# A change to a kernel

A Trainium2 kernel in raw Bass. Each change is traced through the code before it is run; then its result is given, and at the end why.

## The inputs

From the reference program:

~~~python
D_MODEL = 1024
BATCH = 1
SEQ = 256
DEPTH = 2
ATTN_WIDTH = D_MODEL // 2
RNN_WIDTH = D_MODEL - ATTN_WIDTH
DIFF_HEAD_DIM = 64
N_DIFF_HEADS = ATTN_WIDTH // (2 * DIFF_HEAD_DIM)
V_HEAD_DIM = 2 * DIFF_HEAD_DIM
ROT_DIM = DIFF_HEAD_DIM // 4
ROPE_THETA = 500000.0
LRU_BLOCK = 64
N_LRU_BLOCKS = RNN_WIDTH // LRU_BLOCK
CONV_WIDTH = 4
LRU_C = 8.0
D_FF = 4 * D_MODEL
PLE_DIM = 256
Q_BLOCK = 128
EPS = 1e-6
IN_WIDTH = 3 * ATTN_WIDTH + 2 * RNN_WIDTH
DEPTH_2 = 4
N_MIXERS = 3
N_A = (DEPTH_2 + 2) // 3
N_B = (DEPTH_2 + 1) // 3
N_C = DEPTH_2 // 3
N_HEADS = 16
HEAD_DIM = D_MODEL // N_HEADS
D_FF_2 = ((8 * D_MODEL // 3 + 127) // 128) * 128
ROT_DIM_2 = HEAD_DIM // 4
NEG = -1e30
MOBA_BLOCK = 256
MOBA_TOPK = 3
MOBA_Q_CHUNK = 32
MLA_Q_RANK = 384
MLA_KV_RANK = 256
MLA_NOPE = 64
MLA_ROPE = 32
MLA_V = 64
MLA_IN = MLA_Q_RANK + MLA_KV_RANK + MLA_ROPE
_drawn_inputs = setup_inputs
def setup_inputs(seed=0):
    out = dict(first_inputs(seed))
    for name, value in second_inputs(seed + 1).items():
        if name != "x":
            out[name + "_2"] = value
    return out
def setup_inputs(seed=0):
    import zlib
    import numpy as np
    out = dict(_drawn_inputs(seed))
    spreads = {}
    factors = {'lam_q': 3.231,
     'b_gate_a': 8.0,
     'b_gate_x': 8.0,
     'g_ple': 6.744,
     'norm_ffn1_2': 4.065,
     'norm_ffn2_2': 4.866,
     'mla_q_norm_2': 8.0,
     'mla_kv_norm_2': 8.0,
     'final_norm_2': 2.783}
    for name, (base, spread) in spreads.items():
        noise = np.random.default_rng([zlib.crc32(name.encode()), seed]).standard_normal(out[name].shape)
        drawn = base * np.exp(spread * noise) if base else spread * noise
        out[name] = __import__('jax').numpy.asarray(drawn.astype(out[name].dtype))
    for name, factor in factors.items():
        out[name] = (out[name] * factor).astype(out[name].dtype)
    return out
~~~

## The kernel

This version passes the check below. Parts that the changes do not touch are left out, as marked.

~~~python
import math
from contextlib import ExitStack
import numpy as np
import concourse.bass as bass
from concourse import mybir
P = 128
SEQ, D = 256, 1024
TT = SEQ // P
KT = D // P
CH = 2048
RAW, SPLIT = 6, 3
DEPTH_A, DEPTH_B = 2, 4
# ... lines 13 to 16 left out
HEADS, HD = 16, 64
MLA_QR, MLA_KVR, MLA_ROPE = 384, 256, 32
MLA_HD = HD + MLA_ROPE
# ... lines 20 to 24 left out
MIXERS = ["stick", "moba", "mla", "stick"]
# ... lines 26 to 28 left out
CHUNKS_MIX_B = {"stick": 16, "moba": 16, "mla": 12}
# ... lines 30 to 34 left out
C_ID, C_ROT, C_FOLD, C_TRI, C_ALL, C_STRICT, C_CAUSNEG, C_STRNEG = [i * P for i in range(8)]
C_COSM, C_SINM, C_TURN = [8 * P + i * SEQ for i in range(3)]
# ... lines 37 to 48 left out
    def sig(self, name, key, by=1):
        sem = self.sem(name)
        self.count[name] += by
        assert (name, key) not in self.marks, (name, key)
        self.marks[name, key] = self.count[name]
        return sem, by
    def when(self, name, key):
        return self.sem(name), 1 if self.known is None else self.known[name, key]
# ... lines 57 to 69 left out
def write(nc, known, stream, x, pT, positions, gains, gains_T, lam_qk, lru_cols, gates, consts, out):
# ... lines 71 to 74 left out
    with ctx:
        def sb(name, shape, dt=f32):
            return ctx.enter_context(nc.sbuf_tensor(name, shape, dt))
        S = Signals(known, lambda name: ctx.enter_context(nc.semaphore(name)))
        sig, when = S.sig, S.when
        raw = sb("raw", [P, RAW, CH])
        w_hi = sb("w_hi", [P, SPLIT, CH], f32r)
        w_lo = sb("w_lo", [P, SPLIT, CH], f32r)
        h = sb("h", [P, TT, D])
        xn = sb("xn", [P, TT, D])
        xT = sb("xT", [P, KT, 2, SEQ], f32r)
        cat = sb("cat", [P, KT, 2, SEQ], f32r)
        big = sb("big", [P, 10256])
        gain = sb("gain", [P, D])
        gain_T = sb("gain_T", [P, N_NORMS + 1, KT])
        rb_diag = sb("rb_diag", [P, 2 * SEQ])
        rb, diag = rb_diag[:, 0:SEQ], rb_diag[:, SEQ:2 * SEQ]
        cst = sb("cst", [P, C_END])
        ropeA = sb("ropeA", [P, 2, SEQ])
        small = sb("small", [P, 256])
        lru_par = sb("lru_par", [P, DEPTH_A, L_END])
        bfc = sb("bfc", [P, 4, P], bf16)
        acc = ctx.enter_context(nc.psum_tensor("acc", [P, 4, 512], f32))
        tb = ctx.enter_context(nc.psum_tensor("tb", [P, 4, 512], f32))
        ident, rot, fold = cst[:, C_ID:C_ID + P], cst[:, C_ROT:C_ROT + P], cst[:, C_FOLD:C_FOLD + P]
        tri, every, strict = cst[:, C_TRI:C_TRI + P], cst[:, C_ALL:C_ALL + P], cst[:, C_STRICT:C_STRICT + P]
        ident_b, causal_b, strict_b = bfc[:, 0, :], bfc[:, 1, :], bfc[:, 2, :]
        def cut(at, *shape):
            n = int(np.prod(shape))
            v = big[:, at:at + n]
            if len(shape) == 2:
                return v.rearrange("p (a b) -> p a b", a=shape[0])
            if len(shape) == 3:
                return v.rearrange("p (a b c) -> p a b c", a=shape[0], b=shape[1])
            return v
        f_act, f_hid, f_gate, f_up, f_bg, f_bu, f_sum = [cut(512 * i, 512) for i in range(7)]
        def two(ap):
            return ap.rearrange("p (a t) -> p a t", a=2)
        hid = cat[:, 0:6, :, :].rearrange("p (s f) a t -> p s f a t", s=3)
        a_q, a_k = cut(0, 4, SEQ), cut(1024, 4, SEQ)
        a_v = cut(2048, TT, 512)
        a_gr, a_xc, a_r, a_i, a_a, a_th = [cut(3072 + 1024 * i, 4, SEQ) for i in range(6)]
        a_x = cut(9216, 4, SEQ + 3)
        a_bd = xn[:, 0, :].rearrange("p (m f) -> p m f", m=8)
        a_o = cut(5120, TT, 512)
        a_dump = cut(7168, 8, P)
        rb_cos, rb_sin = a_x[:, 0, 3:3 + SEQ], diag
# ... lines 122 to 128 stand in the diff
        probs = flat_xn[:, 0:4 * CAUSAL].rearrange("p (s c) -> p s c", s=4)
        att_T = flat_xn[:, 4 * CAUSAL:4 * CAUSAL + 512]
        s_e = [flat_xn[:, 2 * CAUSAL * i:2 * CAUSAL * (i + 1)].rearrange("p (a b) -> p a b", a=2) for i in range(2)]
        l_pT = [att_T[:, 0:CAUSAL], rb_diag[:, 0:CAUSAL]]
        ss, ms, rms, r0, r1, r2, rstd = [small[:, 2 * i:2 * i + 2] for i in range(7)]
        mx, nmx, sm, rs = [small[:, 16 + 32 * i:48 + 32 * i].rearrange("p (m t) -> p m t", t=2) for i in range(4)]
        lam = small[:, 144:146]
        sp8, sp8n = small[:, 146:154], small[:, 154:162]
        t8a, t8b = small[:, 162:170], small[:, 170:178]
        s8 = [small[:, 178 + 8 * i:186 + 8 * i] for i in range(6)]
        cf = small[:, 226:228]
        first_rstd, ss2 = small[:, 238:240], small[:, 240:242]
        row_scale = small[:, 236:238]
        dots = small[:, 228:232]
        dexp = small[:, 232:236]
        def split_hi(act, c, j=0, i=0):
            k = c + j
            if isinstance(i, int) and k + RAW * i >= N_CHUNKS:
                return
            act.wait_ge(raw_full[k % RAW], 16 * (k // RAW + 1) + 16 * i)
            if k >= SPLIT:
                act.wait_ge(chunk_used, k - SPLIT + 1 + RAW * i)
            act.activation(w_hi[:, k % SPLIT, :], raw[:, k % RAW, :], ACT.Copy).then_inc(hi_done, 1)
        def split_lo(dve, c, j=0, i=0):
            k = c + j
            if isinstance(i, int) and k + RAW * i >= N_CHUNKS:
                return
            dve.wait_ge(hi_done, k + 1 + RAW * i)
            dve.tensor_tensor(w_lo[:, k % SPLIT, :], raw[:, k % RAW, :], w_hi[:, k % SPLIT, :],
                              ALU.subtract).then_inc(lo_done, 1)
        def pool_lo(pool, k):
            pool.wait_ge(hi_done, k + 1)
            pool.wait_ge(lo_done, k)
            pool.tensor_tensor(w_lo[:, k % SPLIT, :], raw[:, k % RAW, :], w_hi[:, k % SPLIT, :],
                               ALU.subtract).then_inc(lo_done, 1)
        def used(eng, k, i=0):
            eng.wait_ge(chunk_used, k + 1 + RAW * i)
        def columns_by_steps(pe, c, dst, tiles, kts, width, i=0, src=None, m=P, after=None):
            src = xT if src is None else src
            pe.wait_ge(lo_done, c + 1 + RAW * i)
            s = c % SPLIT
            order = [(f, kt) for f in range(tiles) for kt in range(kts)]
            if after is not None:
                order.sort(key=lambda step: step[1])
            for f, kt in order:
                at = kt * width + f * m
                hi, lo = w_hi[:, s, at:at + m], w_lo[:, s, at:at + m]
# ... lines 176 to 219 left out
        def h_ready(eng, n, t, half):
            eng.wait_ge(*when("h_new", (n, t, half)))
# ... lines 222 to 246 left out
        def norm_act(act, n):
            for b in range(4):
# ... lines 249 to 252 left out
                last.then_inc(*sig("x_hi", (n, b)))
        def factor_act(act, n):
            for t in range(TT):
                h_ready(act, n, t, 0)
                h_ready(act, n, t, 1)
                to = xn[:, t, :] if n != BRIDGE + 1 else cut(4096 + D * t, D)
                act.activation(to, h[:, t, :], ACT.Square, accum_out=ss[:, t:t + 1]).then_inc(*sig("sumsq", (n, t)))
            if n == BRIDGE + 1:
                for t in range(TT):
                    act.wait_ge(*when("gained", t))
                    act.activation(cut(4096 + D * (2 + t), D), xn[:, t, :], ACT.Square,
# ... lines 264 to 272 left out
        def spread(pe, n, to=tb[:, 3, 0:SEQ]):
# ... lines 274 to 287 left out
        def x_low(dve, n, b):
            dve.wait_ge(*when("x_hi", (n, b)))
# ... lines 290 to 360 left out
        def repeat(eng, turns, last_phase, body, at=0):
            apart = 1 if last_phase else 0
            with eng.Fori(at, turns - apart) as i:
# ... lines 364 to 369 left out
        def up(pe, c, banks, i=0, after=None):
# ... lines 371 to 375 left out
            for f, kt in order:
                at = kt * SEQ + f * P
                hi, lo = w_hi[:, s, at:at + P], w_lo[:, s, at:at + P]
# ... lines 379 to 407 left out
        def mlp_act(act, l, c, n):
            base = HT[("mlp", l)]
            def low(k, j, i=0):
# ... lines 411 to 413 left out
                act.activation(two(f_bu), up_part(k or None, 0, 1), ACT.Copy).then_inc(hid_b, 1)
            def hidden(k, i=0):
                act.wait_ge(hid_t, base + 1 + k + 3 * i)
                act.activation(hid[:, k % 3, :, 0, :], two(f_hid), ACT.Copy).then_inc(hid_hi, 1)
# ... lines 418 to 426 left out
        def mlp_dve(dve, l, c, n):
            base, bb = HT[("mlp", l)], BB[("mlp", l)]
            def hidden(k, j, i=0):
                used(dve, c + j, i)
                dve.wait_ge(hid_b, bb + 1 + k + 3 * i)
                dve.tensor_tensor(two(f_up), up_part(k or None, 0, 0), two(f_bu), ALU.add).then_inc(hid_v, 1)
# ... lines 433 to 437 left out
                dve.tensor_tensor(hid[:, k % 3, :, 1, :], two(f_hid), hid[:, k % 3, :, 0, :],
# ... lines 439 to 469 left out
        def ffn_act(act, f, c, n):
            base, bg = HT[("ffn", f)], BG[("ffn", f)]
            def low_gate(k, j, i=0):
# ... lines 473 to 475 left out
                act.activation(two(f_bg), up_part(k or None, 0, 1), ACT.Copy).then_inc(hid_b, 1)
# ... lines 477 to 479 left out
            def low_up(k, j, i=0):
# ... lines 481 to 483 left out
                act.activation(two(f_bu), up_part(k, 1, 1), ACT.Copy).then_inc(hid_b, 1)
            def hidden(k, i=0):
                act.wait_ge(hid_t, base + 1 + k + 2 * i)
                act.activation(hid[:, k % 2, :, 0, :], two(f_hid), ACT.Copy).then_inc(hid_hi, 1)
# ... lines 488 to 504 left out
        def ffn_dve(dve, f, c, n):
            base, bg, bb = HT[("ffn", f)], BG[("ffn", f)], BB[("ffn", f)]
            def gate_sum(k, j, i=0):
                used(dve, c + j, i)
                dve.wait_ge(hid_b, bb + 1 + 2 * k + 4 * i)
                dve.tensor_tensor(two(f_sum), up_part(k or None, 0, 0), two(f_bg), ALU.add).then_inc(hid_p, 1)
            def gate(k, i=0):
# ... lines 512 to 514 left out
                by_rb(dve, two(f_gate), two(f_sum), n, k == 0).then_inc(hid_u, 1)
            def up_sum(k, j, i=0):
                used(dve, c + j, i)
                dve.wait_ge(hid_b, bb + 2 + 2 * k + 4 * i)
                dve.tensor_tensor(two(f_up), up_part(k, 1, 0), two(f_bu), ALU.add).then_inc(hid_v, 1)
# ... lines 520 to 525 left out
            def hidden_lo(k, i=0):
                dve.wait_ge(hid_hi, base + 1 + k + 2 * i)
                dve.tensor_tensor(hid[:, k % 2, :, 1, :], two(f_hid), hid[:, k % 2, :, 0, :],
# ... lines 529 to 554 left out
        at = [0, 0, 0]
        for kind, l, c, n in PHASES:
            if kind in ("mlp", "ffn"):
                HT[kind, l], BG[kind, l], BB[kind, l] = at
                at[0] += PAIRS_A if kind == "mlp" else PAIRS_B
                at[1] += 0 if kind == "mlp" else PAIRS_B
                at[2] += PAIRS_A if kind == "mlp" else 2 * PAIRS_B
# ... lines 562 to 603 left out
        def heads_out(pe, i, m, v, w):
            g, at = m // 2, SEQ * (m % 2)
            if m % 2 == 0 and g >= 2:
                pe.wait_ge(*when("cat_lo", (i, g - 2)))
            o = [acc[HD * u:HD * u + HD, head_bank(g), at:at + SEQ] for u in range(2)]
            for u in range(2):
                hd = 2 * m + u
                pe.matmul(o[u], v[:, 0, hd * HD:(hd + 1) * HD], w(u)[:, 0:SEQ], start=True, stop=True)
            for u in range(2):
                hd = 2 * m + u
                last = pe.matmul(o[u][:, P:SEQ], v[:, 1, hd * HD:(hd + 1) * HD], w(u)[:, SEQ:CAUSAL], start=False,
                                 stop=True, skip_group_check=True)
            last.then_inc(*sig("head_out", (i, m)))
        def cat_hi(act, i, g):
            act.wait_ge(*when("head_out", (i, 2 * g + 1)))
            act.activation(cat[:, 2 * g:2 * g + 2, 0, :], two(acc[:, head_bank(g), :]), ACT.Copy).then_inc(*sig("cat_hi", (i, g)))
        def cat_lo(dve, i, g):
            dve.wait_ge(*when("cat_hi", (i, g)))
            dve.tensor_tensor(cat[:, 2 * g:2 * g + 2, 1, :], two(acc[:, head_bank(g), :]), cat[:, 2 * g:2 * g + 2, 0, :],
# ... lines 623 to 629 left out
            b_hi, b_lo = w_hi[:, s, at_:at_ + 512], w_lo[:, s, at_:at_ + 512]
            o = acc_tn(t, nn)
            pe.matmul(o, a_hi, b_hi, start=kt == 0, stop=False)
            pe.matmul(o, a_lo, b_hi, start=False, stop=False)
            return pe.matmul(o, a_hi, b_lo, start=False, stop=kt == KT - 1)
        def out_rest(pe, i, c, n):
            pe.wait_ge(*when("cat_lo", (i, 3)))
            out_block(pe, c, 1, 0, 6)
            out_block(pe, c, 1, 0, 7).then_inc(*sig("acc_done", (c, 0, 0)))
            out_block(pe, c, 1, 1, 6)
            out_block(pe, c, 1, 1, 7).then_inc(chunk_used, 1)
            out_block(pe, c, 3, 0, 6)
            out_block(pe, c, 3, 0, 7).then_inc(*sig("acc_done", (c, 0, 1)))
            for kt in range(4):
                last = out_block(pe, c, 2, 1, kt)
            last.then_inc(chunk_used, 1)
            flip_lower(pe, n)()
            for kt in range(4, KT):
                last = out_block(pe, c, 3, 1, kt)
            last.then_inc(chunk_used, 1)
        def out_act(act, c):
            for j in (1, 2):
                split_hi(act, c, j + SPLIT)
        def out_dve(dve, n, c):
            def add(t, nn):
                hv = h[:, t, nn * 512:(nn + 1) * 512]
                dve.tensor_tensor(hv, acc_tn(t, nn), hv, ALU.add).then_inc(*sig("h_new", (n + 1, t, nn)))
            dve.wait_ge(*when("acc_done", (c, 0, 0)))
            add(0, 0)
            used(dve, c + 1)
            add(1, 0)
            split_lo(dve, c, 1 + SPLIT)
            dve.wait_ge(*when("acc_done", (c, 0, 1)))
            add(0, 1)
            x_low(dve, n + 1, 0)
            used(dve, c + 3)
            add(1, 1)
        UNITS = KT * 2
        FED = 12
        BLOCKS = [[], [], [], [], [], [], [0, 1, 2, 3], [4, 5, 6, 7], list(range(8, 18))]
        def plan(turned, per_step, ahead):
# ... lines 671 to 677 stand in the diff
            steps = []
            for p in range(HEADS // 2 + 1):
                units = rest[per_step * p:per_step * (p + 1)] + [("block", k) for k in BLOCKS[p]]
                n = -(-len(units) // 3)
                steps.append([units[0:n], units[n:2 * n], units[2 * n:]])
            return first, steps
        PLAN = {"moba": plan(True, 24, 6), "stick": plan(False, 22, 6)}
        def q_or_k(e):
            b = b_k if e % 3 == 1 else b_q
            return b[:, 2 * (e // 3):2 * (e // 3) + 2, :].rearrange("p a t -> p (a t)")
        def fed_bank(e):
            return acc[:, (2, 0, 1)[e] if e < 3 else (2, 0)[(e - 3) % 2], :]
        def fed_taken(eng, kind, i, e):
# ... lines 691 to 697 stand in the diff
                self.first, self.steps = PLAN[kind]
                self.at = None
            def v_by_steps(self, e):
                pe, k, o = self.pe, self.c + e, fed_bank(e)
                pe.wait_ge(lo_done, k + 1)
                s = k % SPLIT
                for t in range(TT):
                    for kt in range(KT):
                        a_hi, a_lo = xT[:, kt, 0, t * P:(t + 1) * P], xT[:, kt, 1, t * P:(t + 1) * P]
                        b_hi, b_lo = half(w_hi, s, kt, 0), half(w_lo, s, kt, 0)
                        pe.matmul(o[:, t * SEQ:(t + 1) * SEQ], a_hi, b_hi, start=kt == 0, stop=False)
                        pe.matmul(o[:, t * SEQ:(t + 1) * SEQ], a_lo, b_hi, start=False, stop=False)
                        last = pe.matmul(o[:, t * SEQ:(t + 1) * SEQ], a_hi, b_lo, start=False, stop=kt == KT - 1)
                        if (t, kt) == (TT - 1, KT - 1):
                            last.then_inc(chunk_used, 1)
                        yield
            def product(self, e, u, after=None):
                pe, i = self.pe, self.i
                if u == 0:
                    if e >= 3:
                        fed_taken(pe, self.kind, i, e - 3 if e < 5 else e - 2)
                    if e % 3 == 2:
                        self.at = self.v_by_steps(e)
                    else:
                        o = fed_bank(e)
                        self.at = columns_by_steps(pe, self.c + e, lambda f: o[:, f * SEQ:(f + 1) * SEQ],
                                                   2, KT, SEQ, after=after)
# ... lines 725 to 734 stand in the diff
                if k == 0 or OUT_EARLY[k - 1][0] != j:
                    pe.wait_ge(lo_done, c + j + 1)
                if (j, kt) == (0, 0):
                    self.bank_ready(t)
                if k in (0, 8):
                    pe.wait_ge(*when("cat_lo", (i, 1 if k == 0 else 2)))
                last = out_block(pe, c, j, t, kt)
                if k == 7:
                    last.then_inc(chunk_used, 1)
            def bank_ready(self, t):
# ... lines 745 to 753 stand in the diff
                    if u == 8:
                        spread(self.pe, n)
# ... lines 756 to 763 stand in the diff
                self.run(self.steps[p][part])
        def take_dve(dve, kind, i, c, n, e):
# ... lines 766 to 781 stand in the diff
            for t in range(TT):
                last = act.activation(b_v[:, t, g * SEQ:(g + 1) * SEQ], fed_bank(e)[:, t * SEQ:(t + 1) * SEQ], ACT.Copy,
                                      scale=rstd[:, t:t + 1])
            last.then_inc(*sig("v_out", (i, g)))
        def feed_act(act, kind, i, c, c_out, units):
            for unit in units:
                if unit[0] == "product" and unit[2] == UNITS - 1:
                    if unit[1] % 3 == 2:
                        v_take(act, i, c, unit[1])
                    split_hi(act, c, unit[1] + SPLIT)
                if unit == ("block", 7):
                    split_hi(act, c_out, SPLIT)
        def feed_dve(dve, kind, i, c, c_out, n, units):
            for unit in units:
                if unit[0] == "product" and unit[2] == UNITS - 1:
                    if unit[1] % 3 != 2:
                        take_dve(dve, kind, i, c, n, unit[1])
                    split_lo(dve, c, unit[1] + SPLIT)
                if unit[0] == "rotate":
                    turn_dve(dve, i, unit[1])
                if unit == ("block", 7):
                    split_lo(dve, c_out, SPLIT)
        def qkv_act(act, kind, i, c, n):
            split_hi(act, c, SPLIT)
            split_hi(act, c, 1 + SPLIT)
            v_take(act, i, c, 2)
            split_hi(act, c, 2 + SPLIT)
            feed_act(act, kind, i, c, c + FED, PLAN[kind][0])
        def qkv_dve(dve, kind, i, c, n):
            take_dve(dve, kind, i, c, n, 0)
            split_lo(dve, c, SPLIT)
            take_dve(dve, kind, i, c, n, 1)
            if kind == "moba":
                turn_dve(dve, i, 0)
                turn_dve(dve, i, 1)
            split_lo(dve, c, 1 + SPLIT)
            split_lo(dve, c, 2 + SPLIT)
            feed_dve(dve, kind, i, c, c + FED, n, PLAN[kind][0])
        def of_head(buf):
            return lambda hd: buf[HD * (hd % 2):HD * (hd % 2 + 1), hd // 2, :]
        N_PAIRS = HEADS // 2
        def softmax_pe(pe, i, c_out, n, q, k, v, p_T, feed, qk_ready, v_ready):
# ... lines 824 to 907 left out
        def moba_pe(pe, i, c, n):
            feed = Feed(pe, "moba", i, c, c + FED)
            feed.begin(n)
            def qk_ready(p):
                if p % 2 == 0:
                    pe.wait_ge(*when("turned", (i, 3 * (p // 2) + 1)))
# ... lines 914 to 916 left out
            softmax_pe(pe, i, c + FED, n, of_head(b_q), of_head(b_k), b_v, moba_p_T, feed, qk_ready, v_ready)
        def moba_act(act, i, c, n):
            qkv_act(act, "moba", i, c, n)
            steps = PLAN["moba"][1]
            softmax_act(act, i, HD ** -0.5, moba_p_T, True,
                        lambda p, part: feed_act(act, "moba", i, c, c + FED, steps[p][part]))
            out_act(act, c + FED)
        def moba_dve(dve, i, c, n):
            qkv_dve(dve, "moba", i, c, n)
            steps = PLAN["moba"][1]
            softmax_dve(dve, i, HD ** -0.5, lambda p, part: feed_dve(dve, "moba", i, c, c + FED, n, steps[p][part]))
            out_dve(dve, n, c + FED)
        def z_banks(p):
            return tb[:, 2 * (p % 2):2 * (p % 2) + 2, 0:CAUSAL]
        def stick_pe(pe, i, c, n):
            feed = Feed(pe, "stick", i, c, c + FED)
            feed.begin(n)
            q, k = of_head(b_q), of_head(b_k)
            for p in range(N_PAIRS + 1):
                if p < N_PAIRS:
                    if p % 2 == 0:
                        pe.wait_ge(*when("taken", (i, 3 * (p // 2) + 1)))
# ... lines 939 to 970 left out
            out_rest(pe, i, c + FED, n)
        def stick_act(act, i, c, n):
            qkv_act(act, "stick", i, c, n)
            scale = HD ** -0.5
            steps = PLAN["stick"][1]
            def behind(p, part):
                feed_act(act, "stick", i, c, c + FED, steps[p][part])
# ... lines 978 to 996 left out
            out_act(act, c + FED)
        def stick_dve(dve, i, c, n):
            qkv_dve(dve, "stick", i, c, n)
            scale = HD ** -0.5
            steps = PLAN["stick"][1]
            def behind(p, part):
                feed_dve(dve, "stick", i, c, c + FED, n, steps[p][part])
# ... lines 1004 to 1024 left out
            out_dve(dve, n, c + FED)
# ... lines 1026 to 1030 left out
        sq_kv, sq_q, kv_s = cut(2048, 512), cut(2560, 768), cut(3328, 512)
        lat_diag = cut(3840, SEQ)
        kr_buf = cut(9728, SEQ)
# ... lines 1034 to 1036 left out
        LAT_STEPS = [
# ... lines 1038 to 1042 left out
            [[("block", 0), ("block", 1)], [("block", 2), ("block", 3)], []],
            [[("block", 4), ("block", 5)], [("block", 6), ("block", 7)], []],
            [[("block", 8), ("block", 9)], [("block", 10), ("block", 11)], [("block", 12)]],
            [[("block", 13), ("block", 14)], [("block", 15)], [("block", 16), ("block", 17)]]]
        LAT_UNITS = [u for u in LAT_FIRST + [u for step in LAT_STEPS for part in step for u in part] if u[0] != "block"]
        LAT_BANK = {}
        for k_, unit in enumerate(LAT_UNITS):
# ... lines 1050 to 1055 left out
        def lat_free(eng, i, unit):
            kind = unit[0]
            if kind == "q":
                eng.wait_ge(*when("pair_taken", (i, unit[1])))
            elif kind == "k":
                eng.wait_ge(*when("k_taken", (i,) + unit[1:]))
            else:
                eng.wait_ge(*when("v_out", (i,) + unit[1:]))
        class LatFeed(Feed):
# ... lines 1065 to 1068 left out
            def run(self, units):
                for unit in units:
                    if unit[0] == "block":
                        self.block(unit[1])
                        continue
# ... lines 1074 to 1131 left out
        def lat_act(act, i, c, units):
            for unit in units:
                if unit[0] == "q" and unit[1] in Q_ENDS:
                    split_hi(act, c, UP_Q[Q_ENDS[unit[1]]] + SPLIT)
                if unit[0] == "k":
# ... lines 1137 to 1139 left out
                    for u in range(2):
                        last = act.activation(m_k[0:HD, at_ + u:at_ + u + 3:2, :], two(lat_bank(unit)[HD * u:HD * u + HD, :]), ACT.Copy)
# ... lines 1142 to 1153 left out
                if unit == ("block", 7):
                    split_hi(act, c, W_O + SPLIT)
        def lat_take(dve, i, c, p):
# ... lines 1157 to 1160 left out
            dve.tensor_tensor(m_q[:, 2 * p:2 * p + 2, :], two(lat_bank(("q", p))), turn_q.unsqueeze(1).to_broadcast([P, 2, SEQ]),
                              ALU.mult).then_inc(*sig("pair_taken", (i, p)))
        def lat_dve(dve, i, c, units):
            for unit in units:
# ... lines 1165 to 1170 left out
                if unit == ("block", 7):
# ... lines 1172 to 1246 left out
        def mla_dve(dve, i, c, n):
# ... lines 1248 to 1275 left out
            dve.tensor_tensor(two(kv_s), two(acc[:, 2, :]), kv_rb.unsqueeze(1).to_broadcast([P, 2, SEQ]), ALU.mult)\
# ... lines 1277 to 1303 left out
        def a_dst(j):
            half_ = 2 if j in (X1, G1, Q1, K1) else 0
            at_ = 3 if j in (X0, X1) else 0
            return A_DST[j][:, half_:half_ + 2, at_:at_ + SEQ]
# ... lines 1308 to 1313 left out
        def mix_a_pe(pe, l, c, n):
            def product(j, between={}, after=None):
# ... lines 1316 to 1323 left out
            def rotate(j):
                pe.wait_ge(*when("a_raw", (l, j)))
                pe.matmul(A_BANK[j], rot, a_dst(j).rearrange("p a t -> p (a t)"), start=True, stop=True)\
                  .then_inc(*sig("rotated", ("a", l, j)))
            def scores(hd):
                q, k = [[b[HD * u:HD * u + HD, hd, :] for u in range(2)] for b in (a_q, a_k)]
# ... lines 1330 to 1365 left out
            product(X0, after=x_ready(pe, n))
            product(X1, {7: lambda: spread(pe, n)})
            product(G0)
            pe.wait_ge(*when("rb", n))
            product(Q0)
            product(K0, {7: lambda: rotate(Q0)})
# ... lines 1372 to 1378 left out
            rotate(K0)
            product(G1)
# ... lines 1381 to 1383 left out
            pe.wait_ge(*when("turned", ("a", l, Q0)))
            pe.wait_ge(*when("turned", ("a", l, K0)))
            scores(0)
            product(Q1)
            pe.wait_ge(*when("exps", ("a", l, 0)))
            scores(1)
            rotate(Q1)
# ... lines 1391 to 1393 left out
            product(K1)
            value(V0, {4: lambda: rotate(K1)})
            head(0)
            pe.wait_ge(*when("exps", ("a", l, 1)))
            pe.wait_ge(*when("turned", ("a", l, Q1)))
            pe.wait_ge(*when("turned", ("a", l, K1)))
# ... lines 1400 to 1417 left out
        def mix_a_act(act, l, c, n):
            par = lru_par[:, l, :]
            def raw_copy(j):
                used(act, c + j)
                act.activation(a_dst(j), two(A_BANK[j]), ACT.Copy).then_inc(*sig("a_raw", (l, j)))
            def exps(hd):
# ... lines 1424 to 1426 left out
                for u in range(2):
                    m, dst = 2 * hd + u, probs[:, 2 * (hd % 2) + u, :]
                    act.activation(dst[:, 0:P], tb[:, u, 0:P], ACT.Exp, bias=nmx[:, m, 0:1], scale=HD ** -0.5,
                                   accum_out=sm[:, m, 0:1])
                    last = act.activation(dst[:, P:CAUSAL], tb[:, u, P:CAUSAL], ACT.Exp, bias=nmx[:, m, 1:2],
                                          scale=HD ** -0.5, accum_out=sm[:, m, 1:2])
# ... lines 1433 to 1455 left out
            def cat_high(g):
                act.wait_ge(*when("o_T", (l, g)))
                act.activation(cat[:, 2 * g:2 * g + 2, 0, :], two(tb[:, g, :]), ACT.Copy, scale=par[:, L_SUB:L_END])\
# ... lines 1459 to 1518 left out
        def mix_a_dve(dve, l, c, n):
            par = lru_par[:, l, :]
            def take(j):
                used(dve, c + j)
                by_rb(dve, a_dst(j), two(A_BANK[j]), n, j == X0).then_inc(*sig("a_taken", (l, j)))
            def turn(j):
                b, bank = a_dst(j), two(A_BANK[j])
                dve.wait_ge(*when("rotated", ("a", l, j)))
# ... lines 1527 to 1530 left out
                dve.tensor_tensor(b, b, bank, ALU.add).then_inc(*sig("turned", ("a", l, j)))
# ... lines 1532 to 1542 left out
            def stats(hd):
# ... lines 1544 to 1548 left out
                dve.tensor_scalar(nmx[:, pair, :], mx[:, pair, :], -(HD ** -0.5), None, ALU.mult).then_inc(*sig("top", ("a", l, hd)))
# ... lines 1550 to 1577 left out
            def cat_low(g):
                dve.wait_ge(*when("cat_hi", ("a", l, g)))
                dve.scalar_tensor_tensor(cat[:, 2 * g:2 * g + 2, 1, :], two(tb[:, g, :]), par[:, L_SUB:L_END],
# ... lines 1581 to 1646 left out
        def start_act(act):
# ... lines 1648 to 1654 left out
            act.activation(ropeA[:, 1, :], cut(1024, SEQ), ACT.Sin)
            act.activation(ropeA[:, 0, :], cut(1536, SEQ), ACT.Sin).then_inc(*sig("sines", 0))
        def start_dve(dve):
# ... lines 1658 to 1665 left out
            prod = cut(512, 256)
            own(dve.tensor_tensor(prod, cut(0, 256), cut(256, 256), ALU.mult))
# ... lines 1668 to 1682 left out
            ang, turns, angc, tmp = cut(1024, SEQ), cut(1280, SEQ), cut(1536, SEQ), cut(1792, SEQ)
            own(dve.tensor_copy(ang, ropeA[:, 1, :].bitcast(mybir.dt.int32)))
            own(dve.tensor_scalar(ang, ang, cst[:, C_FREQ:C_FREQ + 1], None, ALU.mult))
            magic = 1.5 * 2.0 ** 23
            own(dve.tensor_scalar(turns, ang, 1.0 / (2 * math.pi), magic, ALU.mult, ALU.add))
            own(dve.tensor_scalar(turns, turns, magic, None, ALU.subtract))
            p1 = 6.28125
            p2 = float(np.float32(round((2 * math.pi - p1) * 2 ** 20) / 2 ** 20))
            p3 = 2 * math.pi - p1 - p2
            for part in (p1, p2, p3):
                own(dve.scalar_tensor_tensor(ang, turns, -part, ang, ALU.mult, ALU.add))
            own(dve.tensor_scalar(ang, ang, 3.1415925, -3.1415925, ALU.min, ALU.max))
            own(dve.scalar_tensor_tensor(tmp, ang, -1.0, ang, ALU.mult, ALU.max))
            dve.tensor_scalar(angc, tmp, -1.0, math.pi / 2, ALU.mult, ALU.add).then_inc(*sig("angle", 0))
            dve.wait_ge(*when("sines", 0))
        MIX = {"mix_a": (mix_a_pe, mix_a_act, mix_a_dve), "mlp": (mlp_pe, mlp_act, mlp_dve),
               "ple": (ple_pe, ple_act, ple_dve), "ffn": (ffn_pe, ffn_act, ffn_dve),
               "stick": (stick_pe, stick_act, stick_dve), "moba": (moba_pe, moba_act, moba_dve),
               "mla": (mla_pe, mla_act, mla_dve)}
        raw_full = [S.sem(f"raw_full{s}") for s in range(RAW)]
        hi_done, lo_done, chunk_used = S.sem("hi_done"), S.sem("lo_done"), S.sem("chunk_used")
        hid_t, hid_u, hid_v, hid_g, hid_hi, hid_lo, hid_p, hid_b = [
            S.sem(n_) for n_ in ("hid_t", "hid_u", "hid_v", "hid_g", "hid_hi", "hid_lo", "hid_p", "hid_b")]
        block = ctx.enter_context(nc.Block())
        @block.sync
        def _(sp):
            xv = x.rearrange("(t p) d -> p t d", p=P)
            for t in range(TT):
                sp.dma_start(h[:, t, :], xv[:, t, :]).then_inc(*sig(f"x_in{t}", 0, 16))
            def load(k, row):
                sp.dma_start(raw[:, k, :], stream[row, :, :]).then_inc(raw_full[k], 16)
            for k in range(RAW):
                load(k, k)
            with sp.Fori(0, N_CHUNKS // RAW - 1) as i:
                for k in range(RAW):
                    sp.wait_ge(lo_done, k + 1 + RAW * i)
                    load(k, i * RAW + (RAW + k))
            for t in range(TT):
                sp.wait_ge(*when("normed", (N_NORMS - 1, t)))
                sp.dma_start(out[t * P:(t + 1) * P, :], xn[:, t, :]).then_inc(*sig("stored", t, 16))
            sp.wait_ge(*when("stored", TT - 1))
        @block.gpsimd
        def _(pool):
            pool.memset(a_x[:, :, 0:3], 0.0).then_inc(*sig("zeroed", "x"))
            pool.dma_start(lru_par[:, :, :], lru_cols).then_inc(*sig("start_in", 0, 16))
            pool.dma_start(ropeA[:, 1, :].bitcast(mybir.dt.int32), positions.partition_broadcast(P)).then_inc(*sig("start_in", 1, 16))
            pool.dma_start(cut(0, 512), lam_qk.partition_broadcast(P)).then_inc(*sig("start_in", 2, 16))
            pool.dma_start(gain[:, :], gains[0, :].partition_broadcast(P)).then_inc(*sig("gain_in", BRIDGE, 16))
            for kind, l, c, n in PHASES:
                if kind == "mix_a":
                    pool.wait_ge(*when("sumsq", (n, 1)))
                    pool.dma_start(a_bd, gates[l, :, :]).then_inc(*sig("gates_in", l, 16))
                if n == BRIDGE + 1:
                    pool.wait_ge(*when("gain_in", BRIDGE))
                    for t in range(TT):
                        pool.wait_ge(*when("h_new", (n, t, 1)))
                        pool.tensor_tensor(xn[:, t, :], h[:, t, :], gain[:, :], ALU.mult).then_inc(*sig("gained", t))
                if kind == "mlp":
                    pool_lo(pool, c + CHUNKS_MLP - 2 + SPLIT)
                if kind == "ffn" and l != 2 * DEPTH_B - 1:
                    pool_lo(pool, c + CHUNKS_FFN - 2 + SPLIT)
# ... lines 1744 to 1749 stand in the diff
                        pool.tensor_copy(m_k[HD:P, 8 * g:8 * g + 8, :],
                                         kr_buf[HD:P, :].unsqueeze(1).to_broadcast([P - HD, 8, SEQ]))\
                            .then_inc(*sig("k_rope", (l, g)))
                    pool.wait_ge(*when("h_new", (n + 1, 1, 1)))
                    pool.dma_start(gain[:, :], gains[1, :].partition_broadcast(P)).then_inc(*sig("gain_in", N_NORMS - 1, 16))
        @block.tensor
        def _(pe):
            last_kind = None
            pe.wait_ge(*when("ident_in", 0))
            for kind, l, c, n in PHASES[:-1]:
                norm_pe(pe, n, last_kind)
                MIX[kind][0](pe, l, c, n)
                last_kind = kind
        @block.scalar
        def _(act):
            act.dma_start(cst[:, 0:P], consts[:, 0:P]).then_inc(*sig("ident_in", 0, 16))
            act.dma_start(gain_T[:, :, :], gains_T).then_inc(*sig("gain_T_in", 0, 16))
            act.dma_start(cst[:, P:C_END], consts[:, P:C_END]).then_inc(*sig("const_in", 0, 16))
            act.wait_ge(*when("gain_T_in", 0))
            last_kind = None
            for kind, l, c, n in PHASES:
                if kind != "end":
                    norm_act(act, n)
                if n == 0:
                    for k in range(SPLIT):
                        split_hi(act, k)
                else:
                    split_hi(act, c, -1 + SPLIT)
                factor_act(act, n)
                if n == 0:
                    start_act(act)
                if kind not in ("ffn", "mla", "mix_a"):
                    spread_act(act, n, kind)
                if kind != "end":
                    MIX[kind][1](act, l, c, n)
                last_kind = kind
        @block.vector
        def _(dve):
            dve.wait_ge(*when("x_in0", 0))
            for t in range(TT):
                dve.wait_ge(*when(f"x_in{t}", 0))
                for half_ in range(2):
                    dve.nop().then_inc(*sig("h_new", (0, t, half_)))
# ... lines 1793 to 1807 left out
                        dve.wait_ge(lo_done, c - 1 + SPLIT)
                    if kind != "mlp":
                        split_lo(dve, c, -1 + SPLIT)
                factor_dve(dve, n, kind)
                if kind == "mlp":
                    split_lo(dve, c, -1 + SPLIT)
                if n == 0:
                    start_dve(dve)
                if kind == "mix_a":
                    dve.wait_ge(*when("zeroed", "x"))
                if kind != "end":
                    MIX[kind][2](dve, l, c, n)
                last_kind = kind
    return S.marks
def write_program(new, declare):
    nc = new()
    known = write(nc, None, *declare(nc))
    nc = new()
    write(nc, known, *declare(nc))
    return nc
def constants():
    c = np.zeros((P, C_END), np.float32)
    k, m = np.arange(P)[:, None], np.arange(P)[None, :]
    c[:, C_ID:C_ID + P] = k == m
    half_ = HD // 8
    for h0 in (0, HD):
        for j in range(half_):
            a = h0 + j
            c[a + half_, C_ROT + a] = -1.0
            c[a, C_ROT + a + half_] = 1.0
    c[:, C_FOLD:C_FOLD + P] = (k >= HD) & (m >= HD) & (k % MLA_ROPE == m % MLA_ROPE)
    c[:, C_TRI:C_TRI + P] = -8.0 * (k >= m)
    c[:, C_ALL:C_ALL + P] = -8.0
    c[:, C_STRICT:C_STRICT + P] = k < m
    c[:, C_CAUSNEG:C_CAUSNEG + P] = NEG * (m > k)
    c[:, C_STRNEG:C_STRNEG + P] = NEG * (k >= m)
    pos = np.arange(SEQ, dtype=np.float32)
    r = HD // 4
    inv = np.float32(THETA) ** (-np.arange(0, r, 2, dtype=np.float32) / np.float32(r))
    ang = pos[None, :] * inv[:, None]
    c[:, C_COSM:C_COSM + SEQ] = 1.0
    for f in (0, HD):
# ... lines 1850 to 1856 stand in the diff
    c[:HD, C_TURN:C_TURN + SEQ] = 1.0
    c[HD:, C_TURN:C_TURN + SEQ] = np.concatenate([np.cos(ang), np.cos(ang), -np.sin(ang), np.sin(ang)])
    return c
def column_chunks(w, width=SEQ):
    kt = w.shape[0] // P
    v = w.reshape(kt, P, w.shape[1] // width, width)
    return list(v.transpose(2, 1, 0, 3).reshape(w.shape[1] // width, P, kt * width))
def row_chunks(w):
    return list(w.reshape(w.shape[0] // (2 * P), 2, P, D).transpose(0, 2, 1, 3).reshape(-1, P, 2 * D))
def block_chunks(w):
    v = w.reshape(2, 4, P, 2, 512)
    return [v[k, :, :, n, :].transpose(1, 0, 2).reshape(P, 4 * 512) for n in range(2) for k in range(2)]
def lay_stream(a):
    out = []
    def woven(ups, downs):
        out.extend(u[0] for u in ups)
        for k in range(1, len(downs)):
            out.extend(u[k] for u in ups)
            out.append(downs[k - 1])
        out.append(downs[-1])
    for l in range(DEPTH_A):
        q, k, v, xr, gr = (column_chunks(a["w_in"][l][:, 512 * j:512 * (j + 1)]) for j in range(5))
        out.extend(xr + [gr[0], q[0], k[0], gr[1], q[1], k[1]] + v)
        w_out = row_chunks(a["w_out"][l])
        out.extend(w_out[2:] + w_out[:2])
        woven([column_chunks(a["w_mlp_in"][l])], row_chunks(a["w_mlp_out"][l]))
        out.extend(row_chunks(a["w_ple_gate"][l]))
        out.extend(row_chunks(a["w_ple_proj"][l]))
    def swiglu(f, i):
        gu = a[f + "_w_gate_up_2"][i]
        woven([column_chunks(gu[:, :D_FF_B]), column_chunks(gu[:, D_FF_B:])], row_chunks(a[f + "_w_down_2"][i]))
    for i in range(DEPTH_B):
        swiglu("ffn1", i)
        kind = MIXERS[i]
        if kind == "mla":
            w = a["mla_w_in_2"][0]
            swap = np.roll(np.arange(MLA_ROPE), MLA_ROPE // 2)
            kr = w[:, MLA_QR + MLA_KVR:]
            for parts in ([w[:, MLA_QR:MLA_QR + MLA_KVR]], [w[:, 0:P], w[:, MLA_IN - MLA_HD:], kr[:, swap]], [w[:, P:MLA_QR]]):
                out.extend(column_chunks(np.concatenate(parts, 1)))
            uq = a["mla_w_uq_2"][0].reshape(3, P, HEADS, MLA_HD)
            uq = np.concatenate([uq, uq[..., HD:][..., swap]], -1).transpose(1, 2, 0, 3).reshape(P, 3, CH)
            up_q = [uq[:, j] for j in range(3)]
            ukv = a["mla_w_ukv_2"][0].reshape(MLA_KVR, HEADS, 2, HD).transpose(0, 2, 1, 3)
# ... lines 1901 to 1903 left out
        else:
            w = a["sb_w_qkv_2"][i // 3] if kind == "stick" else a["moba_w_qkv_2"][0]
            o = a["sb_w_o_2"][i // 3] if kind == "stick" else a["moba_w_o_2"][0]
            q, k, v = (column_chunks(w[:, at:at + D]) for at in (0, D, 2 * D))
# ... lines 1908 to 1912 left out
    return np.stack(out)
def lay_out(a):
# ... lines 1915 to 1921 left out
    latent = np.concatenate([a["mla_kv_norm_2"][0], a["mla_q_norm_2"][0], np.zeros((D - MLA_KVR - MLA_QR,), np.float32)])
    lru, gates = [], []
    for l in range(DEPTH_A):
        r = [a["conv_w"][l].reshape(16, P)] + [a[n][l].reshape(4, P) for n in ("conv_b", "b_gate_a", "b_gate_x", "lru_lambda")]
        r.append(a["g_subln"][l].reshape(1, P))
        lru.append(np.concatenate(r))
        bd = np.zeros((P, 8, P), np.float32)
        for m, name in enumerate(("w_gate_a", "w_gate_x")):
            for g in range(8):
                o = HD * (g % 2)
                bd[o:o + HD, 4 * m + g // 2, o:o + HD] = a[name][l][g]
        gates.append(bd.reshape(P, 8 * P))
    p = a["p"][:, 0]
    return {
        "stream": lay_stream(a),
        "x": a["x"][0],
        "pT": np.ascontiguousarray(p.transpose(0, 2, 1).reshape(DEPTH_A, 2, P, SEQ).transpose(0, 2, 1, 3)),
        "positions": a["positions"][0],
        "gains": np.stack([gains[BRIDGE], gains[N_NORMS - 1]]),
        "gains_T": np.ascontiguousarray(np.stack(gains + [latent]).reshape(N_NORMS + 1, KT, P).transpose(2, 0, 1)),
        "lam_qk": np.concatenate([a["lam_q"].reshape(-1), a["lam_k"].reshape(-1)]),
        "lru_cols": np.ascontiguousarray(np.stack(lru).transpose(2, 0, 1)),
        "gates": np.stack(gates),
        "consts": constants(),
    }
def kernel(**inputs):
    import concourse.bacc as bacc
    from concourse.bass_utils import run_bass_kernel_spmd as run
    arrays = lay_out({k: np.asarray(v) for k, v in inputs.items()})
# ... lines 1951 to 1959 left out
~~~

## The check

Each version is built for the chip and then run in the instruction-level simulator with its race detector on. The run must end, and the outputs must be finite and agree with the reference within bounds. A version can fail by a data race, a semaphore race, a deadlock, NaN or inf, wrong values, a read of memory that it has not written, or a refusal by the build. The simulator fills memory that was never written with NaN and refuses most reads of bytes that still belong to an earlier tile.

## Change 1, to the kernel above

~~~diff
--- before.py
+++ after.py
@@ -122,7 +122,7 @@
         b_q, b_k, b_v = cut(0, KT, SEQ), cut(2048, KT, SEQ), cut(4096, TT, D)
         s_l, s_w = [[cut(6144 + 1536 * i + 768 * j, 2, CAUSAL) for j in range(2)] for i in range(2)]
         m_q, m_k, m_v = cut(0, HEADS, SEQ), cut(4096, HEADS, SEQ), cut(8192, TT, D)
-        rot_a = cut(9216, 512)
+        rot_in = [cut(7680 + 512 * j, 512) for j in range(2)]
         p_in = cut(4096, 2, SEQ)
         m_pT = [cut(6144 + 2 * CAUSAL * i, 2, CAUSAL) for i in range(2)]
         flat_xn = xn[:, :, :].rearrange("p a b -> p (a b)")
@@ -671,7 +671,7 @@
             seq = []
             for e in range(3, FED):
                 for u in range(UNITS):
-                    if turned and u == 4 and (e - 1) % 3 != 2:
+                    if turned and u == 12 and (e - 1) % 3 != 2:
                         seq.append(("rotate", e - 1))
                     seq.append(("product", e, u))
             first, rest = seq[:ahead], seq[ahead:]
@@ -691,7 +691,7 @@
             if e % 3 == 2:
                 eng.wait_ge(*when("v_out", (i, e // 3)))
             else:
-                eng.wait_ge(*when("turned" if kind == "moba" else "taken", (i, e)))
+                eng.wait_ge(*when("taken", (i, e)))
         class Feed:
             def __init__(self, pe, kind, i, c, c_out):
                 self.pe, self.kind, self.i, self.c, self.c_out = pe, kind, i, c, c_out
@@ -725,10 +725,6 @@
                 next(self.at, None)
                 if u == UNITS - 1:
                     next(self.at, None)
-            def rotate(self, e):
-                self.pe.wait_ge(*when("taken", (self.i, e)))
-                self.pe.matmul(fed_bank(e), rot, q_or_k(e), start=True, stop=True)\
-                    .then_inc(*sig("rotated", (self.i, e)))
             def block(self, k):
                 pe, i, c = self.pe, self.i, self.c_out
                 j, t, kt = OUT_EARLY[k]
@@ -745,9 +741,9 @@
                 fed_taken(self.pe, self.kind, self.i, 10 + t)
             def run(self, units):
                 for unit in units:
-                    {"product": self.product, "rotate": self.rotate, "block": self.block}[unit[0]](*unit[1:])
+                    if unit[0] != "rotate":
+                        {"product": self.product, "block": self.block}[unit[0]](*unit[1:])
             def begin(self, n):
-                turned = self.kind == "moba"
                 for u in range(UNITS):
                     self.product(0, u, x_ready(self.pe, n))
                 for u in range(UNITS):
@@ -756,8 +752,6 @@
                     self.product(1, u)
                 self.pe.wait_ge(*when("rb", n))
                 for u in range(UNITS):
-                    if turned and u in (4, 14):
-                        self.rotate(u // 14)
                     self.product(2, u)
                 self.run(self.first)
             def some(self, p, part):
@@ -766,16 +760,29 @@
             used(dve, c + e)
             by_rb(dve, two(q_or_k(e)), two(fed_bank(e)), n, e == 0).then_inc(*sig("taken", (i, e)))
         def turn_dve(dve, i, e):
-            b, r = two(q_or_k(e)), two(rot_a)
+            b, r = two(q_or_k(e)), two(rot_in[e % 3])
             cos = cst[:, C_COSM:C_COSM + SEQ].unsqueeze(1).to_broadcast([P, 2, SEQ])
             sin = cst[:, C_SINM:C_SINM + SEQ].unsqueeze(1).to_broadcast([P, 2, SEQ])
-            dve.wait_ge(*when("rotated", (i, e)))
-            if e:
-                dve.wait_ge(*when("turned", (i, e - (1 if e % 3 == 1 else 2))))
-            dve.tensor_tensor(r, two(fed_bank(e)), sin, ALU.mult)
+            dve.wait_ge(*when("rot_in", (i, e)))
+            dve.tensor_tensor(r, r, sin, ALU.mult)
             dve.tensor_tensor(b, b, cos, ALU.mult).then_inc(*sig("own", ("turn", i, e)))
             dve.wait_ge(*when("own", ("turn", i, e)))
             dve.tensor_tensor(b, b, r, ALU.add).then_inc(*sig("turned", (i, e)))
+        def turn_pool(pool, i):
+            for j in range(2):
+                last = pool.memset(rot_in[j], 0.0)
+            last.then_inc(*sig("rot_zero", i))
+            pool.wait_ge(*when("rot_zero", i))
+            for e in range(FED):
+                if e % 3 == 2:
+                    continue
+                pool.wait_ge(*when("taken", (i, e)))
+                if e >= 3:
+                    pool.wait_ge(*when("turned", (i, e - 3)))
+                for at in (0, HD):
+                    for a, b in ((0, 8), (8, 0)):
+                        dma = pool.dma_start(rot_in[e % 3][at + a:at + a + 8, :], q_or_k(e)[at + b:at + b + 8, :])
+                        dma.then_inc(*sig("rot_in", (i, e) if (at, a) == (HD, 8) else (i, e, at, a), 16))
         def v_take(act, i, c, e):
             used(act, c + e)
             g = e // 3
@@ -1744,6 +1751,9 @@
                 if kind == "ple":
                     pool.wait_ge(*when("h_new", (n - 1, 1, 1)))
                     pool.dma_start(p_in, pT[l, :, :, :]).then_inc(*sig("p_in", l, 16))
+                if kind == "moba":
+                    pool.wait_ge(*when("x_hi", (n, 3)))
+                    turn_pool(pool, l)
                 if kind == "mla":
                     pool.wait_ge(*when("kr_done", l))
                     for g in range(2):
@@ -1850,7 +1860,7 @@
         for half_ in range(2):
             rows_ = slice(f + half_ * (r // 2), f + (half_ + 1) * (r // 2))
             c[rows_, C_COSM:C_COSM + SEQ] = np.cos(ang)
-            c[rows_, C_SINM:C_SINM + SEQ] = np.sin(ang)
+            c[rows_, C_SINM:C_SINM + SEQ] = np.sin(ang) if half_ else -np.sin(ang)
             c[rows_, C_FREQ] = inv
     inv = np.float32(THETA) ** (-np.arange(0, MLA_ROPE, 2, dtype=np.float32) / np.float32(MLA_ROPE))
     ang = pos[None, :] * inv[:, None]
~~~

### Trace

1. Hunks in order.
   - Buffers: `rot_a` (`big` 9216..9727) becomes `rot_in`, two [P,512] pieces at 7680..8191 and 8192..8703.
   - `plan`: the moba rotate unit of `e - 1` moves from u 4 to u 12.
   - `fed_taken`: the bank is free at "taken" for both kinds.
   - `Feed.rotate` and its "rotated" signal go; `run` skips rotate units; `begin` loses its two rotates.
   - `turn_dve`: waits "rot_in" instead of "rotated", multiplies `r` in place by sin, and drops the wait on the previous "turned".
   - `turn_pool`: two memsets, semaphores "rot_zero" and "rot_in", four DMAs of 8 rows per q or k chunk.
   - Pool block: calls `turn_pool(pool, l)` after "x_hi" (n,3).
   - `constants`: `C_SINM` is negated on the first half rows.

2. Do the new buffers collide? `b_q` is 0..2047, `b_k` 2048..4095, `b_v` 4096..6143. `m_pT` with CAUSAL = 384 covers 6144..6911 and 6912..7679, so `rot_in` begins where it ends. `s_l`/`s_w` reach 9215 and do overlap, but they carry the stick names. The definition of `moba_p_T` is in a left-out line; no printed line puts it above 7680. `big` has 10256 columns, so 8704 fits.

3. Are earlier users of 7680..8703 done before the memset? The pool waits "x_hi" (n,3) for the moba norm. That is written after the norm's transposes, which depend on the preceding phase's `h`. An ffn phase separates moba from the first stick, and the ffn names lie below 3584. Closed for the printed names.

4. Is the rotation the same mathematically? `rot` has -1 at [a+8, a] and +1 at [a, a+8], so the matmul gave out[a] = -in[a+8] and out[a+8] = in[a]. The DMAs copy rows `at + b` to `at + a` for (0,8) and (8,0): row 0..7 receives 8..15 and the reverse, in both heads (at 0 and 64). The sign moves to `C_SINM`: -sin for `half_` 0, +sin for 1. With r = HD//4 = 16, `r // 2` is 8 and the row sets match. Rows outside stay memset zero, times the table's zeros. `mix_a` still uses `rot`, and the printed lines show its tables as `ropeA` and `rb_sin`, not `C_SINM`. Values agree if the copies have landed.

5. Legality and first writes. The memset is an SBUF write by Pool; the copies are SBUF to SBUF, f32 both sides, 8 partitions in dim 0, 512 contiguous columns, with no cast and no PSUM. Every row of `rot_in` is written by memset before the DVE reads it. The pool waits "rot_zero", attached to the second memset, before any DMA; each Q7 core takes memset 0 before memset 1, so the second's completion covers the first. Closed.

6. PSUM banks after removing the matmul. The old rotation reused `fed_bank(e)` after "taken", so the bank was free only at "turned". Now `by_rb` in `take_dve` is the last reader of that bank and carries "taken", so `fed_taken` on "taken" is enough. `bank_ready` asks for 10 + t: t = 0 gives "taken" 10, t = 1 gives "v_out" 3. Closed.

7. Deadlock? Chunks with e % 3 != 2 are 0,1,3,4,6,7,9,10. DVE order is take 0, take 1, turn 0, turn 1, take 3, then turn 3 in chunk 4's units (u 12), take 4 (u 15), turn 4 in chunk 5, and so on to turn 10 in chunk 11. Pool order is DMAs 0, DMAs 1, then 3 after "turned" 0, 4 after "turned" 1, 6 after "turned" 3. Each pool wait is met by an earlier DVE step than the one that needs the DMA. No cycle.

8. Buffer reuse: DMA 3 writes `rot_in[0]` after "turned" (i,0), whose last add reads `r`. DMA 4 likewise after "turned" 1. The source rows of `b` are overwritten by `b * cos` only after the "rot_in" wait. All of that rests on the wait meaning that the four DMAs of this e are complete.

9. Counts on "rot_in". Each DMA adds 16. For e = 0: 16, 32, 48, 64, with the key (i,0) on the fourth, so the wait is for 64. For e = 1: 80 to 128, wait 128. Key (HD, 8) is the last pair, so the mark is the running total. Within one e, the full total needs all four.

10. Can e = 1's increments satisfy e = 0's wait of 64? `qkv_dve` runs `take_dve(..., 0)`, `split_lo`, `take_dve(..., 1)`, and only then `turn_dve(dve, i, 0)`. The pool's e = 1 iteration waits only `when("taken", (i, 1))`; `if e >= 3` excludes it from any "turned" wait. So nothing makes DMAs 0 finish before DMAs 1 are issued: the pool never waits "rot_in", and the DVE first waits it after "taken" 1. Eight DMAs can be in flight on one semaphore.

11. Does the queue order close this? The Trainium skill (DMA: Bandwidth & Descriptors) says the 16 engines finish independently, that two DMAs in flight sharing a semaphore can let a wait pass before the first has fully landed, and asks for one semaphore per in-flight slot. For example, 60 increments from e = 0 plus 4 early ones from e = 1 reach 64. Then `r * sin` reads rows a DMA is still writing, and `b * cos` overwrites rows it may still read. The queue does not close it.

12. Does it recur? DMAs 4 need "taken" 4, which the DVE gives after turn 3 has passed its wait at 192; DMAs 6 need "taken" 6, after turn 4. DMAs 3 need "turned" 0 and "taken" 3, and turn 1 precedes take 3. So the steady state keeps one group outstanding at a wait. Only e = 0 and 1 overlap.

13. Neighbours in `turn_dve`: the add reads `r` from two instructions earlier; the intervening `b * cos` completes with "own", and the DVE is a FIFO, so its wait covers `r * sin`. The dropped "turned" wait guarded the single `rot_a`; two pieces replace it.

14. Weighing. Arithmetic, banks, space and progress hold. The fault is the wait for 64 on "rot_in", reachable by increments of e = 1. In time, chunk 1's matmuls probably give DMAs 0 long to land, so values may come out right; the missing order remains for the race detector. The kernel's DMA loads elsewhere use separate names (`x_in{t}`, `raw_full{s}`). The dependent data race follows from the same wait, so the forecast is the semaphore race, with some chance that same-queue DMAs are treated as ordered and the version passes.

Verdict before the run: it fails with a semaphore race (chance of passing: 27 in 100).

### Result

The version failed with a semaphore race.

~~~text
SemaphoreRace: Pool (I-177) increments semaphore 132:rot_in from 64 to 80 and is not ordered after DVE (I-14765)'s wait for it >= 64, which can be met by Pool (I-172) (incremented it to 16), Pool (I-173) (incremented it to 32), Pool (I-174) (incremented it to 48), Pool (I-175) (incremented it to 64) and also by Pool (I-173) (incremented it to 32), Pool (I-174) (incremented it to 48), Pool (I-175) (incremented it to 64) and this update: on hardware the wait may pass after either.
~~~

## Trying a fix

Steps 10 and 11 found it. I-172 to I-175 are the four DMAs of e = 0, which reach 64; I-177 is one of e = 1, unordered with the DVE's wait I-14765. Each piece of `rot_in` needs its own semaphore, keeping both copies in flight.

~~~diff
--- before.py
+++ after.py
@@ -764,5 +764,5 @@
             cos = cst[:, C_COSM:C_COSM + SEQ].unsqueeze(1).to_broadcast([P, 2, SEQ])
             sin = cst[:, C_SINM:C_SINM + SEQ].unsqueeze(1).to_broadcast([P, 2, SEQ])
-            dve.wait_ge(*when("rot_in", (i, e)))
+            dve.wait_ge(*when(f"rot_in{e % 3}", (i, e)))
             dve.tensor_tensor(r, r, sin, ALU.mult)
             dve.tensor_tensor(b, b, cos, ALU.mult).then_inc(*sig("own", ("turn", i, e)))
@@ -783,5 +783,5 @@
                     for a, b in ((0, 8), (8, 0)):
                         dma = pool.dma_start(rot_in[e % 3][at + a:at + a + 8, :], q_or_k(e)[at + b:at + b + 8, :])
-                        dma.then_inc(*sig("rot_in", (i, e) if (at, a) == (HD, 8) else (i, e, at, a), 16))
+                        dma.then_inc(*sig(f"rot_in{e % 3}", (i, e) if (at, a) == (HD, 8) else (i, e, at, a), 16))
         def v_take(act, i, c, e):
             used(act, c + e)
~~~

Chunks 0, 3, 6, 9 count on `rot_in0` and 1, 4, 7, 10 on `rot_in1`. The pool waits "turned" of e - 3 before reusing either, so later increments follow the previous wait, and each wait needs all four copies. One more semaphore is used, likely within the limit. A fault hidden by the early stop, perhaps an overlap with left-out lines at 7680 to 8703, is the main remaining risk. Chance of passing: 85 in 100.

The patched version passed the check.

The run confirms that separate counts for the two pieces of `rot_in` remove the fault; the patched version was not run on a chip. It is a cure: each wait now needs all four copies of its own chunk. It gives up no overlap and no part of the change, and costs one more semaphore. The forecast's remaining risk, an overlap with left-out lines, was a guess, and the check reported none. No printed line needs the same mend.

## Why change 1 failed

An increment that a wait did not count is safe when it is ordered after the wait, or after the increments that the wait counted. The first DMA of e = 1 is ordered after neither. Before the change `rotate` signalled "rotated" from matmuls, which complete in program order on one engine, so a later one could not stand in for an earlier one.

A chip would be exposed too: the Trainium skill (DMA: Bandwidth & Descriptors) reports stale data on trn2 when two DMAs in flight share a semaphore. Not run.

The trace in hindsight. The forecast before the first run was right, and step 10 decided it.

Step 13 holds: the add waits on the semaphore of `b * cos`, which the in-order DVE runs after `r * sin`. The patched version keeps those lines.

Step 14 is too broad in saying that DMA loads elsewhere use separate names: the Pool block's loads of `lru_par`, `ropeA` and `lam_qk` all signal `start_in`. The lines that wait for it are not printed.

Step 2 left the definition of `moba_p_T` open because it is not printed. Step 3 closed only for printed names. Step 12 holds by the printed order: from e = 3 on, the "taken" that the pool waits for comes after the DVE has passed its wait for the rotated chunk before.

To carry over. When copies for several buffers signal one semaphore, check for each wait that every increment it does not count is ordered after the wait or after the increments it counts. A wait for the total of all the groups counts them all. Where two groups are in flight together and are waited for one by one, as here, give each its own semaphore.
